# A change to a kernel

A Trainium2 kernel in Tile. Each change is traced through the code before it is run; then its result is given, and at the end why.

## The inputs

From the reference program:

~~~python
D_MODEL = 1024
BATCH = 1
SEQ = 1024
DEPTH = 1
DEC_BATCH = 1
DEC_SEQ = 64
PAST_LEN = 256
CHUNK = 64
N_SB_HEADS = 8
SB_HEAD_DIM = D_MODEL // N_SB_HEADS
D_SB = N_SB_HEADS * SB_HEAD_DIM
SB_BLOCK = 128
N_SG_GROUPS = 4
D_SG = D_MODEL
SG_GROUP_DIM = D_SG // N_SG_GROUPS
SG_CHUNK = 128
N_MEM = 256
N_MEM_HEADS = 4
MEM_HEAD_DIM = D_MODEL // N_MEM_HEADS
D_MEMQ = N_MEM_HEADS * MEM_HEAD_DIM
N_BRANCH = 3
D_FF = -(-8 * D_MODEL // (3 * 256)) * 256
IN_SIZES = (D_SB, D_SB, D_SB, D_SG, D_SG, D_MEMQ)
D_IN = sum(IN_SIZES) + N_BRANCH * D_MODEL
EPS = 1e-6
kernel_name = "stickbreak_gmlp_memory_stream_encoder"
_first_inputs = setup_inputs
_narrow_inputs = setup_inputs
~~~

The reference program's inputs, by name, type and shape:

~~~text
x_prompt: float32 [1, 1024, 1024]
x_sample: float32 [1, 64, 1024]
cache_sb_k: float32 [1, 1, 256, 8, 128]
cache_sb_v: float32 [1, 1, 256, 8, 128]
cache_mem_k: float32 [1, 1, 256, 4, 256]
cache_mem_v: float32 [1, 1, 256, 4, 256]
mem_prompt: float32 [1, 256, 1024]
g_pre_mix: float32 [1, 1024]
w_in: float32 [1, 1024, 9216]
b_gate: float32 [1, 3072]
ln_sg_g: float32 [1, 1024]
ln_sg_b: float32 [1, 1024]
w_spatial: float32 [1, 4, 128, 128]
b_spatial: float32 [1, 4, 128]
g_mem: float32 [1, 1024]
w_mem_kv: float32 [1, 1024, 2048]
w_branch: float32 [1, 3, 1024, 1024]
w_out: float32 [1, 1024, 1024]
g_post_mix: float32 [1, 1024]
g_pre_ffn: float32 [1, 1024]
w_ffn_in: float32 [1, 1024, 5632]
w_ffn_out: float32 [1, 2816, 1024]
g_post_ffn: float32 [1, 1024]
~~~

## The kernel

This version passes the check below. Parts that the changes do not touch are left out, as marked.

~~~python
import math
from contextlib import ExitStack
import concourse.bass as bass
import concourse.tile as tile
from concourse import mybir
from concourse.masks import make_identity
from concourse._compat import with_exitstack
F32 = mybir.dt.float32
F32R = mybir.dt.float32r
AF = mybir.ActivationFunctionType
ALU = mybir.AluOpType
AX = mybir.AxisListType
P = 128
T = 1088
HT = 544
D = 1024
D_FF = 2816
EPS = 1e-6
NSLOT = 40
NSMALL = 11
# ... lines 21 to 33 stand in the diff
OT = 24
SB_GAP = 3
CR_EARLY = 1
CR_NEXT = 3
LA_OUT = 3
LA_MEM = 2
LA_WIN = 2
LA_F1 = 2
# ... lines 42 to 47 stand in the diff
BACKLOG_MEM = 6
BACKLOG_OUT = 10
BACKLOG_END = 6
X_AHEAD = 4
AHEAD = 4
COST = {"pe": (0.0, 0.0), "act": (0.1, 0.00084), "dve": (0.07, 0.00105), "pool": (0.2, 0.0022)}
class Engine:
    def __init__(self, clocks, name, engine):
        self.clocks, self.name, self.engine = clocks, name, engine
    def __getattr__(self, op):
        fn = getattr(self.engine, op)
        def call(*a, **k):
            r = fn(*a, **k)
            rest = list(a) + [v for n, v in k.items() if n not in ("out", "accum_out")]
            outs = [k[n] for n in ("out", "accum_out") if n in k]
            if "out" not in k:
                outs.append(rest.pop(0))
            self.clocks.account(self.name, op, outs, [x for x in rest if hasattr(x, "tensor")])
            return r
        return call
class Clocks:
# ... lines 69 to 72 left out
    def account(self, e, op, outs, ins):
        start = self.t[e]
        for x in ins:
            w = self.wrote.get(x.tensor.name)
            if w:
                start = max(start, w[0] + (0 if w[1] == e else self.LATENCY))
        for x in outs:
            for d in (self.wrote, self.read):
                w = d.get(x.tensor.name)
                if w and w[1] != e:
                    start = max(start, w[0] + self.LATENCY)
        n = max(math.prod(list(x.shape)[1:]) for x in outs + ins) if e != "pe" else math.prod(list(outs[0].shape)[1:])
        if e == "sync":
            self.t[e] = start + 0.45
            nbytes = math.prod(list(outs[0].shape)) * 4
            self.t["bus"] = max(self.t["bus"], start + 1) + nbytes / 360e3
            end = self.t["bus"] + 1
        elif e == "pe":
# ... lines 91 to 107 left out
    def at(self, *tiles):
        return max([self.wrote.get(x.tensor.name, (0,))[0] for x in tiles], default=0) + self.LATENCY
    def done(self, x):
# ... lines 111 to 128 left out
):
    clocks = Clocks()
    clock, at = clocks.t, clocks.at
    nc = Engines(tc.nc, clocks)
    ctx.enter_context(tc.manual_schedule())
    keep = ctx.enter_context(tc.tile_pool(name="keep", bufs=1))
    sm = ctx.enter_context(tc.tile_pool(name="sm", bufs=4))
# ... lines 136 to 139 left out
    def nm(s):
        cnt[0] += 1
        return f"{s}_{cnt[0]}"
    def A(shape, dt=F32, s="a"):
        return arena.tile(shape, dt, tag="s", name=nm(s), bufs=NSLOT)
    def U(shape, dt=F32, s="u"):
        return arena.tile(shape, dt, tag="u", name=nm(s), bufs=NSMALL)
    banks = {"b": [], "t": []}
    def PB():
        t = ps.tile([P, 1024], F32, tag="b", name=nm("pb"), bufs=3)
        banks["b"] = banks["b"][-2:] + [t]
        return t
    def PT():
        t = ps.tile([P, 512], F32, tag="t", name=nm("pt"), bufs=2)
        banks["t"] = banks["t"][-1:] + [t]
        return t
    def psum_free(tag, n=1):
        h = banks[tag]
        return clocks.done(h[n - 1]) if len(h) == (3 if tag == "b" else 2) else 0
    def dtile(shape, s):
        return dram.tile(shape, F32, tag=s, name=s)
# ... lines 161 to 164 left out
    def load(dst, src):
        nc.sync.dma_start(dst, src)
    def store(dst, src):
        nc.sync.dma_start(dst, src)
    def act(out, in_, f=AF.Copy, **kw):
        nc.scalar.activation(out, in_, f, **kw)
    def sub(out, a, b):
        nc.vector.tensor_tensor(out, a, b, op=ALU.subtract)
    def add(out, a, b):
        nc.vector.tensor_tensor(out, a, b, op=ALU.add)
    def mul(out, a, b):
        nc.vector.tensor_tensor(out, a, b, op=ALU.mult)
    def lighter(src, n, cost_dve):
        t = at(src)
        return max(clock["dve"], t) + cost_dve < max(clock["act"], t) + 0.1 + 0.00084 * n
    def split(src, hi, lo):
        n = math.prod(list(src.shape)[1:])
        if src.space == bass.MemoryType.SB and lighter(src, n, DVE_BIAS + 0.07 + 0.00057 * n):
            nc.vector.tensor_copy(hi, src)
        else:
            act(hi, src)
        sub(lo, src, f32(hi))
    def mm3(out, wh, wl, xh, xl, start, stop):
        nc.tensor.matmul(out, lhsT=wh, rhs=xh, start=start, stop=False)
        nc.tensor.matmul(out, lhsT=wh, rhs=xl, start=False, stop=False)
        nc.tensor.matmul(out, lhsT=wl, rhs=xh, start=False, stop=stop)
    def tp(out, in_):
        n = in_.shape[0]
        nc.tensor.transpose(out, in_, ident[:n, :n])
    ident = keep.tile([P, P], F32, tag="ident", name="ident")
    make_identity(tc.nc, ident)
# ... lines 196 to 200 left out
    c_gpm, c_gpf = cols[:, 64:72], cols[:, 72:80]
    ones1 = keep.tile([P, 1], F32, tag="ones1", name="ones1")
    nc.vector.memset(ones1, 1.0)
    memk = [dtile([P, 1024], f"memk{h}") for h in range(4)]
    memv = [dtile([P, 1024], f"memv{h}") for h in range(4)]
    mqT = [[dtile([P, T], f"mqT{r}{p}") for p in "hl"] for r in range(8)]
    qT = [[dtile([P, T], f"qT{r}{p}") for p in "hl"] for r in range(8)]
    kT = [[dtile([P, T], f"kT{r}{p}") for p in "hl"] for r in range(8)]
    vS = [[dtile([P, 1024], f"vS{r}{p}") for p in "hl"] for r in range(8)]
    v8S = [dtile([64, P], f"v8S{r}") for r in range(8)]
    uT = [dtile([P, T], f"uT{r}") for r in range(8)]
# ... lines 212 to 219 stand in the diff
    def later(n, fn, src=()):
        due.append((max([clock[e] for e in ("pe", "act", "dve")]) + 2.5 * n if n else at(*src), fn))
    def tick(all_=False):
        t = max(clock[e] for e in ("pe", "act", "dve"))
        i = 0
        while i < len(due):
            if all_ or due[i][0] <= t:
                due.pop(i)[1]()
            else:
                i += 1
    def stream(*stages):
        st = list(stages)
        streams.append(st)
        return st
    def background(gen, gap, gate=lambda: True):
        last = [clock["pe"]]
        def do():
            last[0] = clock["pe"]
            try:
                next(gen)
                return True
            except StopIteration:
                return False
        stream(("pe", lambda: last[0] + gap if gate() else None, do))
    def go(st):
        again = st[0][2]()
        if again is not True:
            st.pop(0)
        if not st:
            streams[:] = [x for x in streams if x is not st]
        tick()
    def ready(t):
        best, now = None, None
        for st in streams:
            eng, need, _, *rank = st[0]
            rank = rank[0] if rank else 0
            n = need()
            if n is None:
                continue
            if n <= max(clock["pe"], clock[eng]) and clock[eng] <= clock["pe"] + BACK[0]:
                if rank == 0:
                    return st
                if now is None or rank < now[0]:
# ... lines 263 to 267 left out
    def breathe():
        tick()
        while clock["dve"] < clock["pe"] + BACK[0] and clock["act"] < clock["pe"] + BACK[0]:
            st = ready(0)
            if st is None:
                break
            go(st)
    def fill(t):
        while clock["pe"] < t - 0.2:
            st = ready(t - 0.2)
            if st is None:
                break
            go(st)
    def until(cond):
        while not cond():
            st = ready(float("inf"))
            if st is None:
                assert due
                tick(True)
            else:
                go(st)
    def drain():
        until(lambda: not streams)
        while due:
            tick(True)
    raws, wops, steps = [], [], []
    raw_t, wop_t = {}, {}
    nraw, nwop = [0], [0]
    RA = [3]
    LA = [2]
    def get_raw(i):
        return raw_t[i]
# ... lines 300 to 310 left out
        for _ in range(2):
# ... lines 312 to 314 left out
    def wop(fn, *rs):
        wops.append(fn)
        for r in rs:
            first_wop.setdefault(r, len(wops) - 1)
            last_wop[r] = len(wops) - 1
        return len(wops) - 1
    pos = [0]
    def run(n):
        for _ in range(n):
            ws, fn = steps[pos[0]]
            pos[0] += 1
            tiles = [get_wop(w) for w in ws]
# ... lines 327 to 330 left out
        def f():
            r = A([P, nk, 256], F32, "raw")
            w = 256 // len(srcs)
            for i, s in enumerate(srcs):
                load(r[:, :, i * w:(i + 1) * w], s.rearrange("(k p) m -> p k m", p=P))
            return r
        raws.append(f)
        return len(raws) - 1
    def wsplit(src, nk=4):
# ... lines 340 to 342 left out
    X = {}
# ... lines 344 to 346 left out
    PCOL = {"a": (224, 512), "b": (512, 768), "ab": (224, 768)}
    TCOL = {"a": (0, 288), "b": (288, 544), "ab": (0, 544)}
    def strassen_unit(halves, consume, phases=("ab",)):
        r0 = raw_load(halves[0], 4)
        r1 = raw_load(halves[1], 4)
        st = {}
        def blk(i):
# ... lines 354 to 373 left out
        def products(subs):
# ... lines 375 to 400 left out
            def p1(pt):
                v["t1"] = u()
                act(v["t1"], pt)
            def p2(pt):
# ... lines 405 to 407 left out
            def p6(pt):
                v["U2"] = u()
                add(v["U2"], pt, v["t1"])
            def p7(pt):
                v["U3"] = u()
                add(v["U3"], pt, v["U2"])
            def p5(pt):
# ... lines 415 to 417 left out
            def p3(pt):
                add(C(0, 1), pt, v["U4"])
            def p4(pt):
# ... lines 421 to 437 left out
    def conv_pair(parts, xf, halves, evac, post=None, pre=None):
# ... lines 439 to 441 left out
            def f():
                return wsplit(get_raw(rs[i])[:, :, m * P:(m + 1) * P], nk)
            return wop(f, rs[i])
        for m in range(2):
            ws = [mk(i, m) for i in range(len(parts))]
# ... lines 447 to 472 left out
    HALVES = [[(t, s, cols_of(*PCOL[s])) for s in "ab"] for t in range(2)]
    def tile_rows(i):
        if i < 8:
            return [((i % 2) * HT + JCOL[i // 2], P)]
        return [(JCOL[4], 32), (HT + JCOL[4], 32)]
    def segs(i, prompt, sample):
        r = 0
        for t0, n in tile_rows(i):
            a = t0
            while a < t0 + n:
                e = min(t0 + n, 1024) if a < 1024 else t0 + n
                src = prompt[a:e, :] if a < 1024 else sample[a - 1024:e - 1024, :]
                yield src, r, e - a
                r += e - a
                a = e
    def nrows(i):
        return P if i < 8 else 64
    def load_tile(i, prompt, sample, s="xt"):
        t = A([P, D], F32, s)[:nrows(i)]
        for src, r, n in segs(i, prompt, sample):
            load(t[r:r + n, :], src)
        return t
    def rstd_of(ss, n):
        r = sm.tile([P, 1], F32, tag="rstd", name=nm("rstd"), bufs=12)[:ss.shape[0]]
        nc.vector.tensor_scalar(r, ss, 1.0 / n, EPS, op0=ALU.mult, op1=ALU.add)
        nc.gpsimd.tensor_tensor(r, r, mhalf[:ss.shape[0]], op=ALU.pow)
        return r
    def rms_stage(x, d, junk=None):
        def sq():
            xx = d["x"] = x()
            n = xx.shape[0]
            ss = sm.tile([P, 1], F32, tag="ss1", name=nm("ss1"))[:n]
# ... lines 505 to 507 left out
    def scale_stage(get):
        def need():
# ... lines 510 to 521 left out
        src = d["x"]
# ... lines 523 to 537 left out
    def padd(out, a, b):
        nc.gpsimd.tensor_tensor(out, a, b, op=ALU.add)
    def psub(out, a, b):
        nc.gpsimd.tensor_tensor(out, a, b, op=ALU.subtract)
    READY = {}
    def form_stages(j, get, gcol):
# ... lines 544 to 547 left out
        def put(name, src):
            if (name, s) not in READY:
                x_alloc(name, s)
            hi, lo = X[name, s]
            split(src, hi[:, :, c:c + n], lo[:, :, c:c + n])
            READY[name, s] = READY.get((name, s), 0) + n
        def tile_ready(i):
            def need():
# ... lines 556 to 558 left out
        def f0():
# ... lines 560 to 604 left out
    def memkv_pair(h, kv):
        col = kv * D + h * 256
        parts = [([w_mem_kv[0, kh * 512:(kh + 1) * 512, col:col + 256]], 4) for kh in range(2)]
        st = {}
        def evac(m, hi, pt):
            if m == 0:
                st["t"] = U([P, 2, 256], F32, "mkT")
            act(st["t"][:, m, :], pt[:, :256])
            if m == 1:
                stream(("pe", lambda: max(at(st["t"]), psum_free("t")), fin))
        def fin():
# ... lines 616 to 622 left out
            dst = mem_v_prompt if kv else mem_k_prompt
            hl = A([P, 2, 2, 256], F32R, "mhl")
            split(o if kv else t, hl[:, 0], hl[:, 1])
            def put():
                store(dst[0, 0, :, h, :].rearrange("(m p) d -> p m d", p=P), o)
                store((memv if kv else memk)[h], f32(hl).rearrange("p s m d -> p (s m d)"))
# ... lines 629 to 637 left out
    def rows_out(dst, f=None):
# ... lines 639 to 648 left out
        hi = A([P, T], F32R, "rowh")
# ... lines 650 to 696 left out
    def v_out(p):
        def consume(c):
            for m in range(2):
                h = 2 * p + m
                def fin(o, h=h):
                    tm_store(sb_v_prompt, sb_v_sample, h, o)
                    store(v8S[h], o[64:, 8, :])
                    hi, lo = A([P, 1024], F32R, "vrh"), A([P, 1024], F32, "vrl")
# ... lines 705 to 711 left out
    def vg_out(p):
        def consume(c):
            for m in range(2):
                ct = 2 * p + m
                act(c[m], c[m], AF.Gelu_apprx_tanh)
                def fin(o, ct=ct):
                    store(vgS[:8, :, ct * P:(ct + 1) * P].rearrange("t p d -> p t d"), o[:, :8, :])
                    store(vgS[8, :64, ct * P:(ct + 1) * P], o[64:, 8, :])
                transposed(c[m], fin)
        return consume
    COL = {n: i * D for i, n in enumerate(["q", "k", "v", "u", "sv", "mq", "g"])}
# ... lines 723 to 726 left out
    n_win = len(steps) - n_mem
    BR = [2, 1, 0]
    M = {}
    def load_o(b, t, s, gate=lambda: True):
        o0, n = SUBS[s]
        a = t * HT + o0
        for kh in range(2):
            d = {}
            def ld(kh=kh, d=d):
                r = d["r"] = A([P, 4, n], F32, "oraw")
                load(r, osc[b][kh * 4:kh * 4 + 4, :, a:a + n].rearrange("k p n -> p k n"))
            def sp(kh=kh, d=d):
                name = f"B{kh + 1}{t + 1}"
                x_alloc(name, s)
                split(d.pop("r"), *X[name, s])
                READY["o", b, t, s, kh] = True
            yield [("sync", lambda: 0 if b in O_READY and gate() else None, ld), ("act", lambda d=d: at(d["r"]), sp)]
    O_READY = {}
    XR = {}
    def merged_to_x(t):
        a = t * HT
        for s in "ab":
            o0, n = SUBS[s]
            for k2 in range(4):
                if t == 0:
                    XR[s, k2] = (A([P, 2, 2, n], F32R, "Xrh"), A([P, 2, 2, n], F32R, "Xrl"))
# ... lines 753 to 765 stand in the diff
            g = M["g"] = A([P, T], F32, "grow")
            load(g, gsc[b * 8 + 2 * p + m])
        def evac(m, t, pt):
            c = 2 * p + m
            src = pt[:, 224:768]
            if t == 0 and bi == 0:
                M["acc"][c] = A([P, T], F32, "acc")
            dst = M["acc"][c][:, t * HT:(t + 1) * HT]
            g = M["g"][:, t * HT:(t + 1) * HT]
            if bi == 0:
                mul(dst, src, g)
            else:
                mul(g, src, g)
                add(dst, dst, g)
        def post(m, t):
            if p == 3 and m == 1:
                if bi < 2:
                    for s in "ab":
                        for st in load_o(BR[bi + 1], t, s):
                            stream(*st)
                else:
                    merged_to_x(t)
        def xf(k, t, s):
            until(lambda: READY.get(("o", b, t, s, k // 4)))
            return xchunk(k, t, s)
        conv_pair(parts, xf, HALVES, evac, post, pre)
    M["acc"] = {}
    for bi, b in enumerate(BR):
        for p in range(4):
            branch_pair(bi, b, p)
    n_branch = len(steps) - n_mem - n_win
    def post_stages(i, cols_y, rst, res_load, d, gate):
        n = nrows(i)
        def ld():
            d["x"] = res_load()
            d["y"] = cols_y()
        def tr():
            get_y, _ = d.pop("y")
            d["o"] = A([P, D], F32, "o2")[:n]
            for h in range(2):
                pt = PT()[:n]
# ... lines 807 to 812 left out
    def tiles_of(js):
        return [8 for j in js if j == 4] + [2 * j + t for t in range(2) for j in js if j < 4]
    def tile_cols(Y, i, c, pad_n=2):
        a = JCOL[i // 2] - c
        w = 8 // len(Y)
        if i < 8:
            return lambda m: Y[m // w][:, m % w, i % 2, a:a + P], []
        pad = U([P, 8, 64], F32, "ypad")
        for q, y in enumerate(Y):
            act(pad[:, q * w:(q + 1) * w, :].rearrange("p m (t n) -> p m t n", t=2), y[:, :, :, a:a + 32])
        return lambda m: pad[:, m, :], [pad]
    def row_stats(tiles, sq, c, R):
        v = {}
        def cols_():
            for i in tiles:
                a = JCOL[i // 2] - c
                if i < 8:
                    v[i] = sq[:, i % 2, a:a + P]
                else:
                    p = U([P, 2, 32], F32, "sqpad")
                    act(p, sq[:, :, a:a + 32])
                    v[i] = p.rearrange("p t n -> p (t n)")
        stream(("act", lambda: at(sq), cols_),
               ("pe", lambda: max(at(*v.values()), psum_free("t")), lambda: R.update(row_rms(tiles, v))))
    def row_rms(tiles, v):
        r = sm.tile([P, 5], F32, tag="rst5", name=nm("rst5"))
        t = PT()
        for n, i in enumerate(tiles):
            nc.tensor.matmul(t[:nrows(i), n:n + 1], lhsT=v[i], rhs=ones1, start=True, stop=True)
        k = sum(i == 8 for i in tiles)
        for rows, a, b in ((64, 0, k), (P, k, len(tiles))):
            if b > a:
                nc.vector.tensor_scalar(r[:rows, a:b], t[:rows, a:b], 1.0 / D, EPS, op0=ALU.mult, op1=ALU.add)
                nc.gpsimd.tensor_tensor(r[:rows, a:b], r[:rows, a:b], mhalf[:rows].to_broadcast([rows, b - a]),
                                        op=ALU.pow)
        return {i: r[:nrows(i), n:n + 1] for n, i in enumerate(tiles)}
    def mix_tail(js, Y, sq, c):
        H, R = {}, {}
        tiles = tiles_of(js)
        row_stats(tiles, sq, c, R)
        done = [0]
        for n, i in enumerate(tiles):
            d = {}
            st = post_stages(i, lambda i=i: tile_cols(Y, i, c), lambda i=i: R.get(i),
# ... lines 857 to 863 stand in the diff
                k()
                a()
                d.clear()
                H[i] = h
                done[0] += 1
            stream(*st, (e1, n1, sq_))
        for j in js:
            stream(*form_stages(j, lambda i, pop=False: H.pop(i) if pop else H.get(i), c_gffn))
    def out_pair(s, c, n, js, p):
        parts = [([w_out[0, kh * 512:(kh + 1) * 512, p * 256:p * 256 + 256]], 4) for kh in range(2)]
        def evac(m_, hi, pt):
            m = 2 * p + m_
            if m == 0:
                M["Y"] = []
                M["sq"] = A([P, 2, n], F32, "ysum")
            if m % 2 == 0:
                M["Y"].append(A([P, 2, 2, n], F32, "yT"))
            src = pt.rearrange("p (t c) -> p t c", t=2)[:, :, :n] if n > 128 else \
                pt[:, :2 * n].rearrange("p (t c) -> p t c", t=2)
            act(M["Y"][m // 2][:, m % 2], src, scale=c_gpm[:, m:m + 1])
            if m == 0:
                act(M["sq"], src, AF.Square)
            else:
                q = A([P, 2, n], F32, "ysq")
                act(q, src, AF.Square)
                (add if m == 7 else padd)(M["sq"], M["sq"], q)
            if m == 7:
                mix_tail(js, M["Y"], M["sq"], SUBS[s][0] + c)
        if n > 128:
            def xf(k, t, s_):
                hi, lo = XR[s, k // 2]
                return hi[:, k % 2, t, c:c + n], lo[:, k % 2, t, c:c + n]
            conv_pair(parts, xf, [[(t, s, cols_of(512 * t, 512 * t + n)) for t in range(2)]], evac)
        else:
            def xf(k, t, s_):
                hi, lo = XR[s, k // 2]
                return hi[:, k % 2, :, c:c + n], lo[:, k % 2, :, c:c + n]
            conv_pair(parts, xf, [[(0, s, lambda pt: pt[:, :2 * n].rearrange("p (t c) -> p t c", t=2))]], evac)
    for grp in OUT_GROUPS:
        for p in range(4):
            out_pair(*grp, p)
    n_out = len(steps) - n_mem - n_win - n_branch
    def ffn_in_unit(f, phases):
        ca, cb = f * P, D_FF + f * P
        halves = [[w_ffn_in[0, kh * 512:(kh + 1) * 512, ca:ca + P], w_ffn_in[0, kh * 512:(kh + 1) * 512, cb:cb + P]]
                  for kh in range(2)]
# ... lines 910 to 1007 stand in the diff
        s = CR[h] = {}
        s["k"], s["v"] = A([P, 2, 2, 256], F32, "kv"), A([P, 2, 2, 256], F32, "kv")
        cc = s["cc"] = A([P, 2, 2, 256], F32, "cc")
        s["q"] = [(A([P, T], F32, "mqh"), A([P, T], F32, "mql")) for _ in range(2)]
        load(cc[:, 0], cache_mem_k[0, 0, :, h, :].rearrange("(m p) d -> p m d", p=P))
        load(s["k"].rearrange("p s m d -> p (s m d)"), memk[h])
        for dt in range(2):
            for i in range(2):
                load(s["q"][dt][i], mqT[2 * h + dt][i])
        load(s["v"].rearrange("p s m d -> p (s m d)"), memv[h])
        load(cc[:, 1], cache_mem_v[0, 0, :, h, :].rearrange("(m p) d -> p m d", p=P))
        s["q"] = [(f32r(a), f32r(b)) for a, b in s["q"]]
        s["k"], s["v"] = f32r(s["k"]), f32r(s["v"])
    def cross_prep(h):
        s = CR[h]
        t = PT().rearrange("p (d m) -> p d m", d=2)
# ... lines 1024 to 1027 left out
        split(t, s["c"][:, 0], s["c"][:, 1])
        s["o"] = [A([P, T], F32, "mosb") for _ in range(2)]
        s["left"] = 3
    def cross_all():
        scale = 256 ** -0.5
        es, pts, sums = {}, {}, {}
        def sc(h, g):
# ... lines 1035 to 1037 left out
            z = (PB() if g < 2 else PT())[:, :nt * 256].rearrange("p (t m) -> p t m", t=nt)
            for ti in range(nt):
                a = (g * 4 + ti) * P if g < 2 else T - P
                for dt in range(2):
                    qh, ql = s["q"][dt]
                    mm3(z[:, ti, :], qh[:, a:a + P], ql[:, a:a + P], kk[:, 0, dt, :], kk[:, 1, dt, :], dt == 0, dt == 1)
            mx = sm.tile([P, 4], F32, tag="mx", name=nm("mx"))
            sume = sm.tile([P, 4], F32, tag="sume", name=nm("sume"))
            e = A([P, 4, 256], F32, "e")
            nc.vector.tensor_reduce(mx[:, :nt], z, axis=AX.X, op=ALU.max)
            nc.vector.tensor_scalar(mx[:, :nt], mx[:, :nt], -scale, None, op0=ALU.mult)
            for ti in range(nt):
                act(e[:, ti, :], z[:, ti, :], AF.Exp, bias=mx[:, ti:ti + 1], scale=scale,
                    accum_out=sume[:, ti:ti + 1])
# ... lines 1052 to 1058 left out
        def trp(h, g):
            e = es.pop((h, g))
            if g < 2:
# ... lines 1062 to 1065 left out
                hi, lo = A([P, 2, 512], F32R, "pth"), A([P, 2, 512], F32R, "ptl")
# ... lines 1067 to 1075 left out
        def pv(h, g):
            s = CR[h]
            v, cc = s["v"], s["cc"]
            if g < 2:
                hi, lo = pts.pop((h, g))
# ... lines 1081 to 1097 left out
            if s["left"] == 0:
                o = s["o"]
                def put():
                    for dt in range(2):
                        store(osc[2][2 * h + dt], o[dt])
                    if h == 3:
                        O_READY[2] = 0
# ... lines 1105 to 1139 left out
        for _ in range(3):
# ... lines 1141 to 1145 left out
        for _ in range(2):
# ... lines 1147 to 1156 left out
    def sg_norm():
        done = [0]
        for i in range(9):
            n = P if i < 8 else 64
            d = {}
            def ld(i=i, n=n, d=d):
                v = d["v"] = A([P, D], F32, "vt")[:n]
                load(v, vgS[i][:n])
# ... lines 1165 to 1175 left out
            def put(i=i, n=n, d=d):
                store(vgS[i][:n], d["v"])
                done[0] += 1
                if i < 8:
                    d.clear()
# ... lines 1181 to 1196 left out
    def sg_spatial():
        done = [0]
        for ct in range(8):
# ... lines 1200 to 1202 left out
            def ld(ct=ct, sl=sl, d=d):
                v, u = d["v"], d["u"] = A([P, 9, P], F32, "vct"), A([P, T], F32, "urow")
                load(v[:, :8, :], vgS[:8, :, sl].rearrange("t p d -> p t d"))
                load(v[:64, 8, :], vgS[8, :64, sl])
                load(u, uT[ct])
# ... lines 1208 to 1221 left out
            def gate(d=d):
                mul(d["v"], d["v"], d["u"])
            def put(ct=ct, d=d):
                store(osc[1][ct], d["v"])
                d.clear()
                done[0] += 1
                if ct == 7:
                    SG.clear()
                    O_READY[1] = 0
# ... lines 1231 to 1234 left out
    def sb_load(h):
        s = SB[h] = {}
        for n, src, w in (("k", kT, T), ("q", qT, T), ("vv", vS, 1024)):
            pair = []
# ... lines 1239 to 1281 left out
    def sb_all():
        scale = 128 ** -0.5
        masks = sb_masks()
        Ps, As, ATs, osb = {}, {}, {}, {}
        def z(h, b):
# ... lines 1287 to 1291 left out
            for i, c in BATCH[b]:
# ... lines 1293 to 1295 left out
                parts = 1 if Li <= 512 else 2
# ... lines 1297 to 1305 left out
            pr = A([P, 1024], F32, "pr")
# ... lines 1307 to 1314 left out
        def scan(h, b):
            pr, beta = Ps.pop((h, b)), As[h, b]
# ... lines 1317 to 1320 left out
        def trp(h, b):
            a = As.pop((h, b))
            t = PB().rearrange("p (j q) -> p j q", j=8)
            j0 = 0
# ... lines 1325 to 1332 left out
            parts = []
            for i, j0, nb in segs_:
# ... lines 1335 to 1347 left out
                for q in range((nb + 3) // 4):
                    n = min(4, nb - 4 * q)
                    hi, lo = ATs[h, g][q]
# ... lines 1351 to 1355 left out
        def av(h, g):
# ... lines 1357 to 1368 left out
            at = ATs.pop((h, g))
            nb = 2 * g + 2
            for j in range(nb):
                hi, lo = at[j // 4]
                mm3(pt[:, :256], vh[:, j, :], vl[:, j, :], hi[:, j % 4, :], lo[:, j % 4, :], j == 0, j == nb - 1)
            act(osb[h][:, g * 256:(g + 1) * 256], pt[:, :256])
            if g == 3:
                o = osb.pop(h)
                del SB[h]
                def put():
                    store(osc[0][h], o)
                    if h == 7:
                        O_READY[0] = 0
# ... lines 1382 to 1438 left out
        stream(rms_stage(lambda j=j: mt[j], d), scale_stage(lambda d=d: d if "r" in d else None),
               ("pe", lambda d=d: max(at(d["x"]), psum_free("t")) if "cols" in READY else None, fm))
    until(lambda: not any(st[0][0] == "act" for st in streams))
    pt = PT()
# ... lines 1443 to 1447 left out
    H, N = {}, {}
    for n, i in enumerate([0, 1, 2, 3, 8, 4, 5, 6, 7]):
        def ld(i=i):
            H[i] = load_tile(i, x_prompt[0], x_sample[0])
# ... lines 1452 to 1460 left out
    RA[0] = 2
# ... lines 1462 to 1466 left out
    RA[0] = 3
# ... lines 1468 to 1475 left out
    p0 = pos[0]
    stream(("sync", lambda: 0 if pos[0] > p0 else None, lambda: cross_load(0)),
           ("sync", lambda: 0 if pos[0] > p0 + CR_NEXT else None, lambda: cross_load(1)),
           ("pe", lambda: max(at(CR[0]["cc"]), psum_free("t")), lambda: cross_prep(0)))
    run(7 + CR_EARLY)
    BACK[0] = BACKLOG_ATT
    def other():
        sb_load(0)
        for _ in range(4):
# ... lines 1485 to 1489 left out
    until(lambda: 1 in CR and "c" in CR[0])
    for n, _ in enumerate(cross_all()):
# ... lines 1492 to 1494 left out
    while "z_done" not in SB:
        next(ot)
        breathe()
    background(ot, SB_GAP)
    BACK[0] = BACKLOG
    LA[0] = LA_BR
    run(n_branch)
    M["acc"].clear()
    READY.clear()
    LA[0] = LA_OUT
    BACK[0] = BACKLOG_OUT
    run(n_out)
    XR.clear()
    LA[0] = LA_F1
    run(7 * len(FIRST))
    LA[0] = LA_FIN
# ... lines 1511 to 1521 stand in the diff
        'g_pre_mix', 'w_in', 'b_gate', 'ln_sg_g', 'ln_sg_b', 'w_spatial', 'b_spatial', 'g_mem', 'w_mem_kv',
        'w_branch', 'w_out', 'g_post_mix', 'g_pre_ffn', 'w_ffn_in', 'w_ffn_out', 'g_post_ffn']
_OUTS = [((1, 1024, 1024), 'float32'), ((1, 64, 1024), 'float32'),
         ((1, 1, 1024, 8, 128), 'float32'), ((1, 1, 1024, 8, 128), 'float32'),
         ((1, 1, 256, 4, 256), 'float32'), ((1, 1, 256, 4, 256), 'float32'),
         ((1, 1, 64, 8, 128), 'float32'), ((1, 1, 64, 8, 128), 'float32'),
         ((1, 1, 64, 1024), 'float32')]
def kernel(**inputs):
    import numpy as _np
    import concourse.bacc as _bacc
    import concourse.tile as _tile
# ... lines 1533 to 1536 left out
    for name in _INS:
        a = _np.ascontiguousarray(inputs[name])
        arrays[f"in_{name}_dram"] = a
        args.append(nc.dram_tensor(f"in_{name}_dram", a.shape, _mybir.dt.from_np(a.dtype), kind="ExternalInput").ap())
    for i, (shape, dtype) in enumerate(_OUTS):
        dt = _mybir.dt.from_np(_np.dtype(dtype))
        args.append(nc.dram_tensor(f"out_{i}_dram", shape, dt, kind="ExternalOutput").ap())
# ... lines 1544 to 1546 left out
    return tuple(r.results[0][f"out_{i}_dram"] for i in range(len(_OUTS)))
~~~

## The check

Each version is built for the chip and then run in the instruction-level simulator with its race detector on. The run must end, and the outputs must be finite and agree with the reference within bounds. A version can fail by a data race, a semaphore race, a deadlock, NaN or inf, wrong values, a read of memory that it has not written, or a refusal by the build. The simulator fills memory that was never written with NaN and refuses most reads of bytes that still belong to an earlier tile. Tile gives a tile its slot at its first write; tiles of one tag take their slots in the order in which the code first writes them, while other ready work may be reordered; a deadlock over slots is found when the kernel is built. The race detector takes semaphore waits and drains, with what follows from them, as order. Queue order serves between TensorE's matmuls and transposes, except in the row-tile case below; on another engine it does not order a compute instruction's write after an earlier compute instruction's read, whatever the distance. It also counts as data races, when nothing orders them, two engines on one PSUM bank and 32-partition quadrant, reads included; two matmuls from different row tiles of one tiling mode into one bank and quadrant; and two Pool instructions in which different Q7 cores both read or both write the same 16 partitions, the cores being counted from each operand's start partition. A wait on an engine's compute instruction covers its earlier compute instructions. Most reads of SBUF or PSUM bytes last written under another tensor's name are refused, padding included.

## Change 1, to the kernel above

~~~diff
--- before.py
+++ after.py
@@ -21,13 +21,10 @@
 SUBS = {"a": (0, 288), "b": (288, 256)}
 JCOL = [0, 128, 288, 416, 256]
 OUT_GROUPS = [("a", 0, 288, [0, 1, 4]), ("b", 0, 256, [2, 3])]
-FGROUPS = [6, 6, 5, 5]
 SB_LAG = 3
 DVE_BIAS = 0
 G_BIAS = 1
-G2_BIAS = 9
 PE_COL = 0.000417
-PADD = [6, 6, 6]
 LA_FIRST = 2
 O_GAP = 1
 O_FIRST = 43
@@ -42,6 +39,8 @@
 FIRST = ("a", "b")
 LA_FIN = 2
 LA_END = 4
+RA_END = 2
+FA_GATE = [1, 1, 2, 2, 3, 3, 4, 4, 4, 5, 5, 6, 6, 6, 7, 7, 8, 8, 9, 9, 10, 10, 4]
 LA_BR = 4
 BACKLOG = 3
 BACKLOG_ATT = 1000
@@ -212,8 +211,10 @@
     vgS = dtile([9, P, D], "vgS")
     gsc = [dtile([P, T], f"gsc{r}") for r in range(24)]
     osc = [dtile([8, P, T], f"osc{i}") for i in range(3)]
-    x2sc = [dtile([P, D], f"x2sc{t}") for t in range(9)]
-    actS = [dtile([P, T], f"actS{f}") for f in range(22)]
+    x2sc = dtile([T, D], "x2sc")
+    actS = [dtile([P, 1024], f"actS{f}") for f in range(22)]
+    sS = [dtile([P, 11, 64], f"sS{h}") for h in range(2)]
+    tS = [[dtile([P, 512], f"tS{i}_{k}") for k in range(11)] for i in range(2)]
     due = []
     streams = []
     BACK = [BACKLOG_MEM]
@@ -753,13 +754,6 @@
                 hi, lo = XR[s, k2]
                 for k in range(2):
                     split(M["acc"][2 * k2 + k][:, a + o0:a + o0 + n], hi[:, k, t, :], lo[:, k, t, :])
-    GROUPS = [(0, 256, [0, 1]), (256, 160, [2, 4]), (416, 128, [3])]
-    def halves_of(row, g):
-        c, n, _ = GROUPS[g]
-        return row.rearrange("p (t n) -> p t n", t=2)[:, :, c:c + n]
-    def group_out(pt, g):
-        n = GROUPS[g][1]
-        return pt[:, :2 * n].rearrange("p (t n) -> p t n", t=2)
     def branch_pair(bi, b, p):
         parts = [([w_branch[0, b, kh * 512:(kh + 1) * 512, p * 256:p * 256 + 256]], 4) for kh in range(2)]
         def pre(m):
@@ -857,7 +851,12 @@
                              lambda i=i: load_tile(i, x_prompt[0], x_sample[0], "xres"), d,
                              lambda n=n: n < done[0] + AHEAD)
             def keep_x2(i=i, d=d):
-                later(0, lambda o=d["o"]: store(x2sc[i][:nrows(i)], o), [d["o"]])
+                def put(o=d["o"]):
+                    r = 0
+                    for t0, n in tile_rows(i):
+                        store(x2sc[t0:t0 + n], o[r:r + n])
+                        r += n
+                later(0, put, [d["o"]])
             h = {}
             e1, n1, a = rms_stage(lambda d=d: d["o"], h, lambda d=d: d["x"])
             def sq_(a=a, k=keep_x2, d=d, h=h, i=i):
@@ -910,98 +909,281 @@
         def consume(c):
             act(c[0], c[0], AF.Silu)
             mul(c[0], c[0], c[1])
-            later(0, lambda: store(actS[f], c[0]), [c[0]])
+            later(0, lambda: (store(actS[f], c[0][:, :1024]), store(sS[f // 11][:, f % 11], c[0][:, 1024:])), [c[0]])
         strassen_unit(halves, consume, phases)
     for f in range(22):
         ffn_in_unit(f, FIRST if f == 0 else ("ab",))
     n_fin = len(steps) - n_mem - n_win - n_branch - n_out
-    ACT = {}
-    def load_act(f, gate=lambda: True):
-        d = {}
-        def ld():
-            d["r"] = A([P, T], F32, "actr")
-            load(d["r"], actS[f])
-        def sp():
-            hi, lo = A([P, T], F32R, "acth"), A([P, T], F32R, "actl")
-            split(d.pop("r"), hi, lo)
-            ACT[f] = (hi, lo)
-        stream(("sync", lambda: 0 if gate() else None, ld), ("act", lambda: at(d["r"]), sp))
-    f0 = 0
-    fgs = []
-    for ng in FGROUPS:
-        fgs.append(list(range(f0, f0 + ng)))
-        f0 += ng
-    def fout_pair(gi, p, g):
-        fs = fgs[gi]
-        n0 = (len(fs) + 1) // 2
-        pr = [(fs[0], n0), (fs[0] + n0, len(fs) - n0)]
-        parts = [([w_ffn_out[0, a * P:(a + n) * P, p * 256:p * 256 + 256]], n) for a, n in pr]
-        def get(f):
-            until(lambda: f in ACT)
-            return ACT[f]
-        def xf(k, t, s):
-            hi, lo = get(fs[k])
-            a = t * HT + SUBS[s][0]
-            return hi[:, a:a + SUBS[s][1]], lo[:, a:a + SUBS[s][1]]
-        def evac(m_, hi, pt):
-            m = 2 * p + m_
-            if g is None:
-                if gi == 0 and hi == 0:
-                    M["yacc"][m] = A([P, T], F32, "yacc")
-                dst = M["yacc"][m][:, hi * HT:(hi + 1) * HT]
-                if gi == 0:
-                    nc.vector.tensor_copy(dst, pt[:, 224:768])
+    NK = 11
+    FO = {}
+    def fo_src(blk, k):
+        return FO[blk, k // 2 if k < NK - 1 else -1][:, k % 2 if k < NK - 1 else blk[1]]
+    def fout_load(p1):
+        order = [(t, h, q) for t, h, qs in ((0, 0, range(5)), (0, None, [5]), (0, 1, range(5)), (1, 1, range(5)),
+                                            (1, None, [5]), (1, 0, range(5))) for q in qs]
+        for n, (t, h, q) in enumerate(order):
+            def ld(t=t, h=h, q=q):
+                x = A([P, 2, 512], F32, "fa")
+                for i in range(2):
+                    f = h * NK + 2 * q + i if q < 5 else i * NK + NK - 1
+                    load(x[:, i], actS[f][:, t * 512:t * 512 + 512])
+                if q < 5:
+                    FO[(t, h), q] = x
                 else:
-                    add(dst, dst, pt[:, 224:768])
+                    FO[(t, 0), -1] = FO[(t, 1), -1] = x
+            stage = [("sync", lambda n=n: 0 if pos[0] >= p1 + FA_GATE[n] else None, ld)]
+            if t == 1 and h != 1:
+                def s1(q=q):
+                    if q < 5:
+                        x = FO[(1, 0), q]
+                        padd(x, x, FO[(1, 1), q])
+                    else:
+                        x = FO[(1, 0), -1]
+                        padd(x[:, 0], x[:, 0], x[:, 1])
+                    FO["s1", q] = True
+                stage.append(("pool", lambda q=q: at(FO[(1, 0), q if q < 5 else -1]), s1))
+            stream(*stage)
+        def lds():
+            FO["sr"] = [A([P, NK, 64], F32, "fsr") for _ in range(2)]
+            for h in range(2):
+                load(FO["sr"][h], sS[h])
+        def sps():
+            big = [A([P, 8, 2, 64], F32R, "fs") for _ in range(2)]
+            small = A([P, 2, 3, 2, 64], F32R, "fs")
+            for h in range(2):
+                q = FO["s", h] = (big[h], small[:, h])
+                for i, (a, n) in enumerate(((0, 8), (8, 3))):
+                    split(FO["sr"][h][:, a:a + n], q[i][:, :n, 0], q[i][:, :n, 1])
+            del FO["sr"]
+        stream(("sync", lambda: 0 if pos[0] >= p1 + FA_GATE[-1] else None, lds),
+               ("act", lambda: at(*FO["sr"]), sps))
+    def fout_begin():
+        sel = FO["sel"] = U([P, 2, 64], F32, "sel")
+        for i in range(2):
+            add(sel[:, i], ident[:, :64], ident[:, 64:])
+    def w_raw(k, c, n=512):
+        def f():
+            r = U([P, n], F32, "fw")
+            load(r, w_ffn_out[0, k * P:(k + 1) * P, c:c + n])
+            return r
+        raws.append(f)
+        return len(raws) - 1
+    def t_raw(i, k):
+        def f():
+            r = U([P, 512], F32, "fw")
+            load(r, tS[i][k])
+            return r
+        raws.append(f)
+        return len(raws) - 1
+    def fsplit(src):
+        t = A([P, 2, 512], F32R, "fop")
+        split(src, t[:, 0], t[:, 1])
+        return t
+    def fout_ops(name, k):
+        B = {"11": lambda: w_raw(k, 0), "12": lambda: w_raw(k, 512), "21": lambda: w_raw(NK + k, 0),
+             "22": lambda: w_raw(NK + k, 512)}
+        r = [x() for x in {"p1": [B["11"]], "p2": [B["21"]], "p6": [B["12"], B["11"], B["22"]],
+                           "p7": [B["22"], B["12"]], "p5": [lambda: t_raw(0, k)], "p3": [B["22"]],
+                           "p4": [B["21"], lambda: t_raw(1, k)]}[name]]
+        def w():
+            x = [get_raw(i) for i in r]
+            if name == "p6":
+                psub(x[0], x[0], x[1])
+                sub(x[2], x[2], x[0])
+                later(0, lambda: store(tS[0][k], x[0]), [x[0]])
+                later(0, lambda: store(tS[1][k], x[2]), [x[2]])
+                return fsplit(x[2])
+            if name == "p7":
+                sub(x[0], x[0], x[1])
+            elif name == "p4":
+                psub(x[0], x[0], x[1])
+            return fsplit(x[0])
+        def a():
+            def src(t, h):
+                until(lambda: ((t, h), k // 2 if k < NK - 1 else -1) in FO)
+                return fo_src((t, h), k)
+            if name in ("p1", "p2", "p4", "p5"):
+                return fsplit(src(*{"p1": (0, 0), "p2": (0, 1), "p4": (1, 1), "p5": (1, 0)}[name]))
+            if name == "p6":
+                until(lambda: ("s1", k // 2) in FO)
+                x = src(0, 0)
+                sub(x, src(1, 0), x)
+                return fsplit(x)
+            if name == "p7":
+                x = U([P, 512], F32, "fs3")
+                psub(x, src(1, 1), src(0, 0))
+                return fsplit(x)
+            x = src(0, 1)
+            psub(x, x, src(0, 0))
+            return fsplit(x)
+        return wop(w, *r), wop(a)
+    SAMPLE = {"p1": (0, True, True), "p2": (1, True, True), "p5": (0, True, False), "p3": (1, False, True)}
+    def fout_mm(pt, a, w, jp, js, k):
+        for j in js:
+            mm3(pt[:, (j % 2) * 512:(j % 2) * 512 + 512], a[:, 0, j * P:(j + 1) * P], a[:, 1, j * P:(j + 1) * P],
+                w[:, 0], w[:, 1], k == 0, k == NK - 1)
+    def fout_sample(name, w, k):
+        h, first, last = SAMPLE[name]
+        if k == 0 and first:
+            FO["e"] = PT()
+        s = FO["s", h][k // 8][:, k % 8].rearrange("p i n -> p (i n)")
+        for i in range(2):
+            nc.tensor.matmul(FO["e"], lhsT=s, rhs=w[:, i], start=first and k == 0 and i == 0,
+                             stop=last and k == NK - 1 and i == 1)
+        if k == NK - 1 and last:
+            e = FO.pop("e")
+            if name == "p1":
+                FO["y"] = A([P, 2, 512], F32, "ys")
+                act(FO["y"][:, 0], e)
+            elif name == "p2":
+                FO["y1"] = U([P, 512], F32, "ys1")
+                add(FO["y1"], e, FO["y"][:, 0])
             else:
-                dst = halves_of(M["yacc"][m], g)
-                n = GROUPS[g][1]
-                add(dst, dst, group_out(pt, g))
-                sq = A([P, 2, n], F32, "ysq")
-                act(sq, dst, AF.Square)
-                if lighter(sq, 2 * n, G2_BIAS + 0.07 + 0.00114 * n):
-                    nc.vector.tensor_scalar(dst, dst, c_gpf[:, m:m + 1], None, op0=ALU.mult)
-                else:
-                    act(dst, dst, scale=c_gpf[:, m:m + 1])
-                if m == 0:
-                    M["sq"] = sq
-                else:
-                    (padd if m < PADD[g] else add)(M["sq"], M["sq"], sq)
-                if m == 7:
-                    ffn_tail(GROUPS[g][2], M.pop("sq"), GROUPS[g][0])
-        def post(m_, hi):
-            m = 2 * p + m_
-            if gi + 1 < len(fgs) and hi == 1 and m < len(fgs[gi + 1]):
-                load_act(fgs[gi + 1][m])
-        if g is None:
-            conv_pair(parts, xf, HALVES, evac, post)
-        else:
-            conv_pair(parts, lambda k, t, s: tuple(halves_of(r, g) for r in get(fs[k])),
-                      [[(0, "", lambda pt: group_out(pt, g))]], evac)
-    def ffn_tail(js, sq, c):
-        R = {}
-        tiles = tiles_of(js)
-        done = [0]
-        Y = [M["yacc"][m].rearrange("p (o t n) -> p o t n", o=1, t=2) for m in range(8)]
-        row_stats(tiles, sq, c, R)
-        for n, i in enumerate(tiles):
-            def res(i=i):
-                t = A([P, D], F32, "x2r")[:nrows(i)]
-                load(t, x2sc[i][:nrows(i)])
-                return t
-            d = {}
-            def put(i=i, d=d):
-                done[0] += 1
-                for dst, r, nr in segs(i, y_prompt[0], y_sample[0]):
-                    store(dst, d["o"][r:r + nr, :])
-                d.clear()
-            stream(*post_stages(i, lambda i=i: tile_cols(Y, i, 0), lambda i=i: R.get(i), res, d,
-                                lambda n=n: n < done[0] + AHEAD), ("sync", lambda d=d: at(d["o"]), put))
-    M["yacc"] = {}
-    for gi in range(len(fgs)):
-        for g in range(3) if gi == len(fgs) - 1 else (None,):
-            for p in range(4):
-                fout_pair(gi, p, g)
+                add(FO["y"][:, 1], e, FO["y"][:, 0])
+                sample_out()
+    def sample_out():
+        def do():
+            y = [FO["y1"], FO["y"][:, 1]]
+            pt = PB()
+            for i in range(2):
+                nc.tensor.matmul(pt[:, i * 512:(i + 1) * 512], lhsT=FO["sel"].rearrange("p i n -> p (i n)"), rhs=y[i],
+                                 start=True, stop=True)
+            c = A([P, 2, 512], F32, "yc")
+            act(c[:64], pt[:64].rearrange("p (i n) -> p i n", i=2))
+            for i in range(2):
+                square(8, i, c[:64, i])
+                mul(c[:64, i], c[:64, i], FO["g"][:64, i * 512:(i + 1) * 512])
+        stream(("pe", lambda: max(at(FO["y"], FO["y1"]), psum_free("b")), do))
+    SQ, RES = {}, {}
+    def square(j, m, src):
+        n = src.shape[0]
+        ss = sm.tile([P, 1], F32, tag="ssf", name=nm("ssf"), bufs=18)[:n]
+        act(U([P, 512], F32, "junk")[:n], src, AF.Square, accum_out=ss)
+        SQ.setdefault(j, {})[m] = (ss, src)
+        if len(SQ[j]) == 2:
+            s0, s1 = SQ[j][0][0], SQ[j][1][0]
+            add(s0, s0, s1)
+            SQ[j]["r"] = rstd_of(s0, D)
+            n_ = n
+            def ld():
+                x = RES[j] = A([P, D], F32, "x2r")[:n_]
+                load(x, x2sc[j * P:j * P + n_])
+            def put(m):
+                src = SQ[j][m][1]
+                x = RES[j][:, m * 512:(m + 1) * 512]
+                nc.vector.scalar_tensor_tensor(x, src, SQ[j]["r"], x, op0=ALU.mult, op1=ALU.add)
+            def out(m):
+                x = RES[j][:, m * 512:(m + 1) * 512]
+                store(y_prompt[0][j * P:(j + 1) * P, m * 512:(m + 1) * 512] if j < 8 else
+                      y_sample[0][:, m * 512:(m + 1) * 512], x)
+            need = ("dve", lambda: max(at(RES[j], SQ[j]["r"]), at(SQ[j][0][1], SQ[j][1][1])))
+            st = [x for m in range(2) for x in ((*need, lambda m=m: put(m)),
+                                                ("sync", lambda: at(RES[j]), lambda m=m: out(m)))]
+            if j in RES:
+                stream(*st)
+            else:
+                stream(("sync", lambda: 0, ld), *st)
+    def res_early(j):
+        x = RES[j] = A([P, D], F32, "x2r")
+        load(x, x2sc[j * P:j * P + P])
+    def scaled(j0, m, c, eng):
+        for i in range(2):
+            square(j0 + i, m, c[:, i])
+        g = FO["g"][:, m * 512:(m + 1) * 512]
+        for i in range(2):
+            eng(c[:, i], c[:, i], g)
+    def pmul(out, a, b):
+        nc.gpsimd.tensor_tensor(out, a, b, op=ALU.mult)
+    def pair(pt):
+        return pt.rearrange("p (i n) -> p i n", i=2)
+    def fout_post(name, jp, pt):
+        def new(key):
+            FO[key, jp] = A([P, 2, 512], F32, key)
+            return FO[key, jp]
+        src = pair(pt)
+        if name == "p1":
+            act(new("t1"), src)
+        elif name == "p2":
+            c = new("C11")
+            add(c, src, FO["t1", jp])
+            scaled(2 * jp, 0, c, pmul)
+        elif name == "p6":
+            t = FO["t1", jp]
+            add(t, src, t)
+        elif name == "p7":
+            add(new("U3"), src, FO["t1", jp])
+        elif name == "p5":
+            c = new("C22")
+            add(c, src, FO["U3", jp])
+            t = FO["t1", jp]
+            add(t, src, t)
+            scaled(4 + 2 * jp, 1, c, pmul)
+        elif name == "p3":
+            t = FO.pop(("t1", jp))
+            add(t, src, t)
+            scaled(2 * jp, 1, t, mul)
+    def last_tile(j, pt):
+        u = FO["U3", j // 2][:, j % 2]
+        add(u, pt[:, (j % 2) * 512:(j % 2) * 512 + 512], u)
+        square(4 + j, 0, u)
+        mul(u, u, FO["g"][:, :512])
+    def fout_step(name, k):
+        ws = fout_ops(name, k)
+        def f(tiles):
+            w, a = tiles
+            if name == "p1" and k == 0:
+                FO["g"] = A([P, D], F32, "gpf")
+                load(FO["g"], g_post_ffn.to_broadcast([P, D]))
+            for jp in range(2):
+                if k == 0:
+                    fill(psum_free("b"))
+                    FO["pt", jp] = PB()
+                pt = FO["pt", jp]
+                fill(at(w, a))
+                fout_mm(pt, a, w, jp, (2 * jp, 2 * jp + 1), k)
+                if k == NK - 1:
+                    fout_post(name, jp, pt)
+                breathe()
+            if name in SAMPLE:
+                until(lambda: ("s", 1) in FO)
+                fout_sample(name, w, k)
+        steps.append((ws, f))
+    def fout_last():
+        kept = []
+        def first(k, ws):
+            def f(tiles):
+                w, a = tiles
+                kept.append((w, a))
+                if k == 0:
+                    fill(psum_free("b"))
+                    FO["pt", 0] = PB()
+                fill(at(w, a))
+                fout_mm(FO["pt", 0], a, w, 0, (0, 1), k)
+                breathe()
+                if k == NK - 1:
+                    for j in range(2):
+                        last_tile(j, FO["pt", 0])
+            steps.append((ws, f))
+        def rest(j):
+            def f(tiles):
+                if j == 2:
+                    fill(psum_free("b"))
+                    FO["pt", 1] = PB()
+                res_early(4 + j)
+                for k, (w, a) in enumerate(kept):
+                    fout_mm(FO["pt", 1], a, w, 1, (j,), k)
+                    if k % 3 == 2:
+                        breathe()
+                last_tile(j, FO["pt", 1])
+            steps.append(([], f))
+        for k in range(NK):
+            first(k, fout_ops("p4", k))
+        for j in (2, 3):
+            rest(j)
+    for name in ("p1", "p2", "p6", "p7", "p5", "p3"):
+        for k in range(NK):
+            fout_step(name, k)
+    fout_last()
     n_fout = len(steps) - n_mem - n_win - n_branch - n_out - n_fin
     CR = {}
     def cross_load(h):
@@ -1511,11 +1693,11 @@
     run(n_fin - 7 * len(FIRST) - 7)
     BACK[0] = BACKLOG_END
     p1 = pos[0]
-    for n, f in enumerate(fgs[0]):
-        load_act(f, lambda n=n: pos[0] > p1 + n)
+    fout_load(p1)
     run(7)
     LA[0] = LA_END
-    drain()
+    RA[0] = RA_END
+    fout_begin()
     run(n_fout)
     drain()
 _INS = ['x_prompt', 'x_sample', 'cache_sb_k', 'cache_sb_v', 'cache_mem_k', 'cache_mem_v', 'mem_prompt',
~~~

### Trace

1. The hunks in order, without judgement.
- Constants: FGROUPS, G2_BIAS and PADD go. RA_END = 2 and FA_GATE, a list of 23 numbers, arrive.
- DRAM: x2sc becomes one [T, D] tile, actS[f] becomes [P, 1024], and sS (two of [P, 11, 64]) and tS (22 of [P, 512]) are new.
- GROUPS, halves_of and group_out go.
- keep_x2 stores by tile_rows.
- The ffn_in consume stores c[0] in two parts, to actS[f] and to sS[f // 11][:, f % 11].
- The final product becomes a Strassen scheme: fout_load, fout_ops, fout_mm, fout_sample, fout_post and fout_last, on tags "s" (40 slots), "u" (11), PSUM "b" (3) and "t" (2).
- The end: fout_load(p1) before run(7), the drain() after it removed, RA[0] = RA_END, fout_begin().

2. Shapes of the new stores. c[0][:, :1024] goes to [P, 1024] and c[0][:, 1024:] is 1088 - 1024 = 64 columns, to sS[..][:, f % 11] of shape [P, 64]. For f = 0, 10, 11 and 21 the places are sS[0][:,0], sS[0][:,10], sS[1][:,0] and sS[1][:,10]. All 22 columns are eventually written, each once. This closes.

3. x2sc. Tiles 0 to 7 store 128 rows at (i % 2) * 544 + JCOL[i // 2], and tile 8 stores 32 rows at 256 and 32 at 800. Starts for even tiles are 0, 128, 288, 416, and for odd ones 544, 672, 832, 960. Together with 256 to 287 and 800 to 831 these cover 0 to 1087 exactly. Reads at j * P for j = 0..7 and 64 rows at 1024 are therefore inside written rows. The tile stores come long before. This closes.

4. Slots of "s". Does a dictionary entry in FO hold a slot? The passing code kept 44 tiles in ACT and never removed one, beside 8 yacc, on 40 slots, so a held Python name does not hold a slot; the later accesses do. The new set in p1 is at most 22 "fa", 3 "fs", 1 "fpg" row for g, and 2 "t1" and 1 "ys" towards its end, plus the split operands in flight. The largest operand is [P, 8, 2, 64] or [P, 2, 512], both 4096 bytes, below the 4608 of [P, 9, P]. In fout_last, kept holds 22 operands, but the (1,1) blocks die as k advances and the others are dead. The exact lookahead in get_wop is left out, so the peak in p1 cannot be formed; nothing printed exceeds 40.

5. The new padd, psub and pmul calls take "fa", "fw", "fs3", c and g tiles, all SBUF. The PSUM sources (pt, e) are read by act and by add on VectorE, each with one PSUM input. The Trainium skill's PSUM page forbids GpSimd there, and no new Pool call names PSUM. This closes.

6. PSUM groups. FO["pt", jp] is [P, 1024], two banks, and each j writes its own 512 columns with start at k == 0 in its first mm3 matmul. Two output groups are open but in different banks, so the clearing of bits over one bank harms nothing. FO["e"] is one bank, with start only at k == 0, i == 0 of p1 (and p5), carried into p2 (and p3). That is one accumulation over 22 steps. This closes.

7. The DRAM scratch tS. The store of x[0] and x[2] is issued by later in p6, and t_raw(0, k) is loaded for p5, eleven p7 steps after; t_raw(1, k) is later still. With lookahead of a few steps the writes precede the reads.

8. Now the time of the activation loads. Which units have stored when each load is issued? n_fin covers units 0 to 21 in order. The code runs `run(n_fin - 7 * len(FIRST) - 7)` and then sets `p1 = pos[0]`, so the last seven steps, p1+1 to p1+7 as counted by pos, are still to come. Unit 21 has its last product there. Its `consume(c)` takes both c[0] and c[1], and p4 supplies the last block, so `store(actS[f], ...)` for f = 21 cannot be issued before pos is p1+7.

9. The order list by hand: n = 0..4 is (0,0,q), reading f = 0..9. n = 5 is (0, None, 5), where `f = ... else i * NK + NK - 1` gives 10 for i = 0 and 21 for i = 1. n = 6..10 is (0,1,q), f = 11..20. n = 11..15 is (1,1,q), n = 16 is (1,None,5), again f = 10 and 21, and n = 17..21 is (1,0,q).

10. The gates: FA_GATE[5] is 3. The stage is `("sync", lambda n=n: 0 if pos[0] >= p1 + FA_GATE[n] else None, ld)`. It tests only pos, never whether actS[21] is stored. From pos = p1+3 its need is 0, and ready() returns a rank-0 stream once 0 <= max(clock) and the sync clock is within BACK[0] = 6 of pe. Four whole steps, p1+3 to p1+6, lie between that gate and the last product.

11. Might the stream happen to be held back until after the store? breathe and fill issue any ready stream; a load costs the sync clock only 0.45, and the eligible ones before n = 5 are five, ten DMAs or about 4.5 in total, spread over three gates. Their sources were stored by units 0 to 9, long ago. The step bodies of strassen_unit are left out, but the passing code gated its own loads on these same steps. No printed line waits for unit 21.

12. Would Tile order the load after the later store? Its dependencies come from the access history when each instruction is traced. The load is traced first, so the later store is ordered after it as a write after a read. The load takes bytes of actS[21] that nothing has written.

13. The same question for the samples: FA_GATE[-1] is 4, and lds does `load(FO["sr"][h], sS[h])` for h = 1 with all eleven columns. At p1+4, columns 0 to 9 are stored by units 11 to 20, but column 10 belongs to unit 21. That is a second unwritten read. Formerly load_act at this place asked only for f = 0..5, and later groups came after the drain.

14. n = 16 has gate 7, FA_GATE[16] = 8 to be exact by position: entries 14 and 15 are 7 and 7, entry 16 is 8. That is the first fout step, where the store still depends on the last evacuation and a later(0, ...). It is less early, but equally unguarded.

15. Weighing: shapes, rows, banks and Pool operands close. The first fault met is the load of actS[21] at pos p1+3 while its only writer comes at p1+7 or after; the sS[1] column follows one step on. It does not depend on engine timing on the chip, because the code itself traces the read first. The forecast is a refusal over a read of never-written memory; NaN in the outputs would be the consequence if the read were allowed.

Verdict before the run: it reads memory that it has not written, or goes out of bounds (chance of passing: 7 in 100).

### Result

The version produced NaN or inf.

~~~text
NonfiniteError: actS21_219 has 65536 nan elements, 100%
~~~

## Trying a fix

Steps 10 to 13 found it: the 65536 NaN elements of `actS21_219` are the 128 x 512 values of the n = 5 load. This repair ties every `fa` load, and the `sS` load, to its issued stores; larger gate numbers would not follow a deferred store.

~~~diff
--- before.py
+++ after.py
@@ -910,5 +910,6 @@
             act(c[0], c[0], AF.Silu)
             mul(c[0], c[0], c[1])
-            later(0, lambda: (store(actS[f], c[0][:, :1024]), store(sS[f // 11][:, f % 11], c[0][:, 1024:])), [c[0]])
+            later(0, lambda: (store(actS[f], c[0][:, :1024]), store(sS[f // 11][:, f % 11], c[0][:, 1024:]),
+                              STORED.add(f)), [c[0]])
         strassen_unit(halves, consume, phases)
     for f in range(22):
@@ -916,4 +917,5 @@
     n_fin = len(steps) - n_mem - n_win - n_branch - n_out
     NK = 11
+    STORED = set()
     FO = {}
     def fo_src(blk, k):
@@ -923,4 +925,5 @@
                                             (1, None, [5]), (1, 0, range(5))) for q in qs]
         for n, (t, h, q) in enumerate(order):
+            need_f = [h * NK + 2 * q + i if q < 5 else i * NK + NK - 1 for i in range(2)]
             def ld(t=t, h=h, q=q):
                 x = A([P, 2, 512], F32, "fa")
@@ -932,5 +935,6 @@
                 else:
                     FO[(t, 0), -1] = FO[(t, 1), -1] = x
-            stage = [("sync", lambda n=n: 0 if pos[0] >= p1 + FA_GATE[n] else None, ld)]
+            stage = [("sync", lambda n=n, fs=need_f: 0 if pos[0] >= p1 + FA_GATE[n] and STORED.issuperset(fs) else None,
+                      ld)]
             if t == 1 and h != 1:
                 def s1(q=q):
@@ -956,5 +960,5 @@
                     split(FO["sr"][h][:, a:a + n], q[i][:, :n, 0], q[i][:, :n, 1])
             del FO["sr"]
-        stream(("sync", lambda: 0 if pos[0] >= p1 + FA_GATE[-1] else None, lds),
+        stream(("sync", lambda: 0 if pos[0] >= p1 + FA_GATE[-1] and len(STORED) == 2 * NK else None, lds),
                ("act", lambda: at(*FO["sr"]), sps))
     def fout_begin():
~~~

`STORED` gains f only after both its stores are traced, so every scratch load follows its writers. `until` can still progress: with no stream eligible it runs `due`, which holds the missing store. The sample load now falls at the first output step, moving five `s` tiles later beside the 22 `fa` tiles; the count seems below 40. The untried output product may still hide a slot deadlock or a race on tag `u`. Chance of passing: 72 in 100.

The patched version passed the check.

The run confirms that the patched version passes; it was not run on a chip. The patch cures the fault, but no run tested the `sS` hunk alone. It gives up an overlap: the f = 10 half of the n = 5 load now waits for f = 21. "every scratch load" is too wide: `x2sc` and `tS` loads gained no test. The message does not number the load; n = 5 follows from the code, since only n = 5 and n = 16 read `actS[21]` and n = 5 has the earlier gate and the earlier stream. That `due` "holds the missing store" rests on left-out lines.

## Why change 1 failed

Tile takes a dependency from the order in which the code issues the accesses, and `pos` says nothing of a store handed to `later`; that comes from the code, the NaN fill from the stated check. Before the change `load_act` read early units at this place, and the loads of later groups came after the `drain()`.

A chip would be harmed too (not run): the load would fetch stale DRAM bytes, and the later store would be ordered behind it, so `p2` and `p3`, which both read the first 512 columns of `actS[21]` from that load, would be wrong.

The trace in hindsight. The cause was reached; steps 8 to 12 decided it. Step 15 forecast a refusal, with NaN "in the outputs" only if the read were allowed; the message reports NaN in the DRAM tile itself. Step 6 is false: "carried into p2 (and p3)" and "one accumulation over 22 steps" hold only for `p5` with `p3`; `SAMPLE` gives `p1` and `p2` each first and last True, two groups of 11. Step 4's "fpg" is `gpf`, and its list omits the two `fsr` tiles. Steps 7 and 8 leaned on left-out lookahead and `strassen_unit` lines. Step 13's `sS[1]` fault is real by the code and closed in the patched version; the message does not show it.

To carry over. When loads of DRAM scratch are moved ahead of the end of the phase that produces it, find at each gate the source that is produced last and check that the gate cannot open before that source's store is issued; a step counter alone does not show this where the store is deferred.
